# A change to a kernel

A Trainium2 kernel in raw Bass for eight cores. Each change is traced through the code before it is run; then its result is given, and at the end why.

## The inputs

From the reference program:

~~~python
D_MODEL = 1024
BATCH = 16
SEQ = 256
DEPTH = 1
DEC_BATCH = 8
DEC_SEQ = 1024
PAST_LEN = 512
GRID_W = 64
N_DIFF_HEADS = 6
DIFF_HEAD_DIM = 64
DIFF_V_DIM = 2 * DIFF_HEAD_DIM
N_FOURIER_HEADS = 4
FOURIER_HEAD_DIM = 64
D_FOURIER = N_FOURIER_HEADS * FOURIER_HEAD_DIM
D_ATTN = N_DIFF_HEADS * DIFF_V_DIM
D_MIX = D_FOURIER + D_ATTN
D_QK = N_DIFF_HEADS * 2 * DIFF_HEAD_DIM
D_IN = D_FOURIER + 2 * D_QK + D_ATTN
D_FF = 2816
CONV_W = 3
ROPE_THETA = 10000.0
EPS = 1e-6
Q_BLOCK = 128
def setup_inputs(seed: int = 0) -> dict:
    key = jax.random.key(seed)
    ks = jax.random.split(key, 26)
    f32 = jnp.float32
    def nrm(k, shape, s):
        return jax.random.normal(k, shape, f32) * s
    return {
        'x_prompt': nrm(ks[0], (BATCH, SEQ, D_MODEL), 1.0),
        'x_sample': nrm(ks[1], (DEC_BATCH, DEC_SEQ, D_MODEL), 1.0),
        'cache_k': nrm(ks[2], (DEC_BATCH, DEPTH, N_DIFF_HEADS, PAST_LEN, 2, DIFF_HEAD_DIM), 1.0),
        'cache_v': nrm(ks[3], (DEC_BATCH, DEPTH, N_DIFF_HEADS, PAST_LEN, DIFF_V_DIM), 1.0),
        'c': nrm(ks[4], (DEC_BATCH, D_MODEL), 1.0),
        'c_ctx': nrm(ks[5], (D_MODEL,), 1.0),
        'norm1_g': 1.0 + nrm(ks[6], (DEPTH, D_MODEL), 0.02),
        'norm2_g': 1.0 + nrm(ks[7], (DEPTH, D_MODEL), 0.02),
        'w_ada': nrm(ks[8], (DEPTH, D_MODEL, 6 * D_MODEL), 0.5 * D_MODEL ** -0.5),
        'b_ada': nrm(ks[9], (DEPTH, 6 * D_MODEL), 0.02),
        'w_in': nrm(ks[10], (DEPTH, D_MODEL, D_IN), D_MODEL ** -0.5),
        'q_norm_g': 1.0 + nrm(ks[11], (DEPTH, DIFF_HEAD_DIM), 0.02),
        'k_norm_g': 1.0 + nrm(ks[12], (DEPTH, DIFF_HEAD_DIM), 0.02),
        'lam_q1': nrm(ks[13], (DEPTH, DIFF_HEAD_DIM), 0.1),
        'lam_k1': nrm(ks[14], (DEPTH, DIFF_HEAD_DIM), 0.1),
        'lam_q2': nrm(ks[15], (DEPTH, DIFF_HEAD_DIM), 0.1),
        'lam_k2': nrm(ks[16], (DEPTH, DIFF_HEAD_DIM), 0.1),
        'subln_g': 1.0 + nrm(ks[17], (DEPTH, DIFF_V_DIM), 0.02),
        'w_out': nrm(ks[18], (DEPTH, D_MIX, D_MODEL), D_MIX ** -0.5),
        'w_gate': nrm(ks[19], (DEPTH, D_MODEL, D_FF), D_MODEL ** -0.5),
        'w_up': nrm(ks[20], (DEPTH, D_MODEL, D_FF), D_MODEL ** -0.5),
        'conv_w': nrm(ks[21], (DEPTH, CONV_W, D_FF), CONV_W ** -0.5),
        'conv_b': nrm(ks[22], (DEPTH, D_FF), 0.02),
        'w_down': nrm(ks[23], (DEPTH, D_FF, D_MODEL), D_FF ** -0.5),
    }
~~~

## The kernel

This version passes the check below. Parts that the changes do not touch are left out, as marked.

~~~python
import numpy as np
import ml_dtypes
import concourse.bass as bass
import concourse.mybir as mybir
from concourse.bass_utils import run_bass_kernel_spmd
from contextlib import ExitStack
F32 = mybir.dt.float32
BF16 = mybir.dt.bfloat16
AF = mybir.ActivationFunctionType
ALU = mybir.AluOpType
D = 1024
H = 6
DFF = 2816
NFC = DFF // 128
EPS = 1e-6
LAM_INIT = 0.8 - 0.6 * 1.0
NCORES = 8
NTOK = 1536
NV = 171
V_BADA, V_N1, V_N2, V_CS, V_CC, V_CW, V_CB, V_QG, V_KG, V_SG = 0, 48, 56, 64, 72, 80, 146, 168, 169, 170
def build_nc():
    nc = bass.Bass("TRN2", target_bir_lowering=False)
    def din(name, shape, dt=F32):
        return nc.dram_tensor(name, list(shape), dt, kind="ExternalInput").ap()
    def dout(name, shape, dt=F32):
        return nc.dram_tensor(name, list(shape), dt, kind="ExternalOutput").ap()
# ... lines 27 to 36 left out
    w_down = din("w_down", [8, 128, NFC, 128])
    c_bf = din("c_bf", [128, 4, 128], BF16)
    c_rope = din("c_rope", [128, 2, 1024])
    c_dftc = din("c_dftc", [128, 256], BF16)
    c_dfts = din("c_dfts", [128, 8, 2048], BF16)
    c_dftp = din("c_dftp", [128, 2, 512], BF16)
    yT = dout("yT", [128, 3, 8, 512])
    nkT = dout("nkT", [128, H, 512])
    nv = dout("nv", [2, H, 256, 128])
    es = ExitStack()
    with es:
        def sb(name, shape, dt=F32):
            return es.enter_context(nc.sbuf_tensor(name, list(shape), dt))
        def sem(name):
            return es.enter_context(nc.semaphore(name))
        ps_all = es.enter_context(nc.psum_tensor("ps_all", [128, 4096], F32))
        def bank(i, n=512, off=0):
            return ps_all[:, i * 512 + off: i * 512 + off + n]
        vec = sb("vec", [128, NV])
        cbf = sb("cbf", [128, 4, 128], BF16)
# ... lines 57 to 62 left out
        lamb = sb("lamb", [128, 256])
        epsc = sb("epsc", [128, 1])
        tmp16 = sb("tmp16", [128, 3, 16])
        dftc = sb("dftc", [128, 256], BF16)[:]
        dftp = sb("dftp", [128, 2, 512], BF16)[:]
        lamjunk = sb("lamjunk", [128, 128])
        R0 = 73728
        ARENA_BYTES = R0 + 129024
        arena = sb("arena", [128, ARENA_BYTES // 4])
        def carve(off, shape, dt=F32):
            n = 1
            for s_ in shape[1:]:
                n *= s_
            if dt == F32:
                assert off + 4 * n <= ARENA_BYTES
                ap = arena[:, off // 4: off // 4 + n]
            else:
                assert off + 2 * n <= ARENA_BYTES
                ap = arena[:, off // 4: off // 4 + n // 2].bitcast(BF16)
            if len(shape) == 3:
                ap = ap.rearrange("p (a b) -> p a b", a=shape[1])
            elif len(shape) == 4:
                ap = ap.rearrange("p (a b c) -> p a b c", a=shape[1], b=shape[2])
            return ap
        x = [carve(b * 16384, [128, 8, 512]) for b in range(3)]
        hT = carve(49152, [128, 8, NTOK], BF16)
        mixT = hT
# ... lines 90 to 94 left out
        V_own = carve(R0, [128, 12, 768], BF16)
        qT = carve(R0 + 18432, [128, 6, NTOK], BF16)
        kT_own = carve(R0 + 36864, [128, 6, NTOK], BF16)
        xfT = carve(R0 + 55296, [128, 2, NTOK], BF16)
        win_slots = [carve(R0 + 61440 + i * 8192, [128, 8, 512], BF16) for i in range(3)]
        sq_r = [carve(R0 + 86016 + i * 1024, [128, 512], BF16) for i in range(2)]
        qnb_r = [carve(R0 + 88064 + i * 1024, [128, 512], BF16) for i in range(2)]
# ... lines 102 to 107 left out
        kst_r = [carve(R0 + 118784 + i * 2048, [128, 512]) for i in range(2)]
        kT_cache = carve(R0 + 122880, [128, 6, 512], BF16)
        V_cache = carve(R0 + 61440, [128, 4, 768], BF16)
        dfts = carve(R0 + 67584, [128, 8, 2048], BF16)
        u_tok = carve(R0 + 100352, [128, 12, 512], BF16)
        E_r = [carve(R0 + 67584 + i * 2048, [128, 2, 512], BF16) for i in range(3)]
        o3 = R0 + 73728
        zcS = [carve(o3 + i * 2048, [128, 512]) for i in range(2)]; o3 += 4096
# ... lines 116 to 120 left out
        NPS = 3
# ... lines 122 to 130 left out
        NGU = 6
# ... lines 132 to 146 left out
        d_rope, d_dftc, d_dftp, d_dfts, d_vc, d_wout, d_ck = [
            sem("d_" + n) for n in ("rope", "dftc", "dftp", "dfts", "vc", "wout", "ck")]
# ... lines 149 to 166 left out
        pj_mm = sem("pj_mm")
        xf_cp = sem("xf_cp")
# ... lines 169 to 176 left out
        t2_ok = sem("t2_ok")
        qk_ok = sem("qk_ok")
        kc_ok = sem("kc_ok")
        v_mm = sem("v_mm")
# ... lines 181 to 184 left out
        fu_eva = sem("fu_eva")
        fu_evd = sem("fu_evd")
        f2_mm = sem("f2_mm")
        f2_eva = sem("f2_eva")
        f2_evd = sem("f2_evd")
        qk_mm = sem("qk_mm")
        e_ok = sem("e_ok")
        av_mm = sem("av_mm")
        ab_a = sem("ab_a")
# ... lines 194 to 222 left out
        units = []
# ... lines 224 to 227 left out
        NU = len(units)
        def q_unit(i):
            return units[i][1:] if 0 <= i < NU and units[i][0] == "q" else None
        def rope_no(u):
            return sum(1 for x_ in range(6, u) if order[x_][1] < 2)
        def rope_before(u):
            last = [x_ for x_ in range(6, u - 1) if order[x_][1] < 2 and x_ % 2 == u % 2]
            return rope_no(last[-1]) + 1 if last else 0
        def kp_no(u):
            return sum(1 for x_ in range(6, u) if order[x_][1] == 2 and order[x_][0] >= 8)
        def last_unit(g):
            return max(u for u in range(42) if order[u][0] // 4 == g)
# ... lines 240 to 242 left out
        for gi, (hh, q0, nq, p_) in enumerate(groups):
# ... lines 244 to 246 left out
        NA = len(aun)
# ... lines 248 to 274 left out
        def means_before(t, banks):
            done = [x[1] for u in range(max(0, t - 2)) for x in fin_at[u] if x[0] == "c1" and mean_bank[x[1]] in banks]
            return max(done) + 1 if done else 0
        def fin_bufs(g):
            if groups[g][2] == 256:
                s_ = g % NPS
                return zcP[0][s_], zcP[1][s_], ocP[0][s_], ocP[1][s_], ofP[s_], osqP[s_], olnP[s_]
            return zcS[0], zcS[1], ocS[0], ocS[1], ofS, osqS, olnS
        def oz_banks(g):
            if groups[g][2] == 256:
                bO, bZ = (4, 5) if g % 2 == 0 else (6, 7)
                return bank(bO, 256, 0), bank(bO, 256, 256), bank(bZ, 256, 0), bank(bZ, 256, 256)
            return bank(4), bank(5), bank(6), bank(7)
        def k_tile(g, ti):
            hh, q0, nq, p_ = groups[g]
            j = 8 + 2 * p_ + ti if nq == 256 else ti
            if nq == 512 and ti >= 8:
                return kT_cache[:, hh, (ti - 8) * 128:(ti - 7) * 128]
            return kT_own[:, hh, j * 128:(j + 1) * 128]
        def v_tile(g, ti):
            hh, q0, nq, p_ = groups[g]
            j = 8 + 2 * p_ + ti if nq == 256 else ti
            if nq == 512 and ti >= 8:
                return V_cache[:, ti - 8, hh * 128:(hh + 1) * 128]
            return V_own[:, j, hh * 128:(hh + 1) * 128]
        f2 = [(fc, [8 + 2 * p_, 9 + 2 * p_], dftp, 256, 1024 + 256 * p_, 0, 256) for p_ in range(2) for fc in range(2)] \
            + [(fc, list(range(8)), dfts, 1024, 0, c0, 512) for fc in range(2) for c0 in (0, 512)]
        def ffn_bank(f, i):
            return (6 * f + i) % 8
        def taps(ap, a, e):
            return ap[:, 1024:1536].rearrange("p (s t) -> p s t", s=2)[:, :, a:e]
        def pe_program(h):
            def ada_part(j, slots, landed, done, bk):
                for qq in range(4):
                    h.wait_ge(landed[qq], done)
                    for c2 in range(2):
                        c = 2 * qq + c2
                        for k in range(8):
                            ins = h.matmul(bank(bk, 2, 2 * c), slots[qq][:, k, c2 * 128:(c2 + 1) * 128], sT[:, k, :], start=(k == 0), stop=(k == 7))
                    ins.then_inc(ada_mm, 1)
            def sumsq1(b):
                h.wait_ge(sq1_ok, 2 * b + 2)
                for k in range(8):
                    ins = h.matmul(bank(b), ones_bf, sq1[:, k, :], start=(k == 0), stop=(k == 7))
                ins.then_inc(ss1_mm, 1)
            h.wait_ge(d_cbf, 16)
            h.wait_ge(s_pre, 3)
# ... lines 322 to 326 left out
            for t in range(NU + 4):
                d = q_unit(t - 4)
                if d and d[0] >= 2 and d[1] < 2:
# ... lines 330 to 332 left out
                    if w > 0:
                        h.wait_ge(t2_ok, w)
                    h.matmul(bank(5), perm, qnb_r[u % 2], start=True, stop=True).then_inc(rot_mm, 1)
                c_ = q_unit(t - 2)
                if c_ and c_[0] >= 2:
# ... lines 338 to 340 left out
                    if v >= 2:
                        h.wait_ge(ln_ok, v - 1)
                    h.matmul(bank(3 + u % 2), blk64, sq_r[u % 2], start=True, stop=True).then_inc(ms_mm, 1)
                if t >= NU:
                    continue
                step = units[t]
                if step[0] == "q":
# ... lines 348 to 354 left out
                    if 3 <= u < 9:
                        h.wait_ge(xf_cp, u - 2)
                    if u >= 9:
                        h.wait_ge(qn_ok, u - 8)
                    for k in range(8):
                        ins = h.matmul(bank(u % 3), win_slots[g % 3][:, k, mc * 128:(mc + 1) * 128], hT[:, k, b * 512:(b + 1) * 512],
                                       start=(k == 0), stop=(k == 7))
                    ins.then_inc(pj_mm, 1)
                else:
                    j = step[1]
# ... lines 365 to 368 left out
            for i in range(12):
# ... lines 370 to 379 left out
                for k in range(8):
                    ins = h.matmul(bank(B7), hT[:, k, i * 128:(i + 1) * 128], win_slots[1][:, k, :], start=(k == 0), stop=(k == 7))
                ins.then_inc(v_mm, 1)
            h.wait_ge(d_dftc, 16)
            h.wait_ge(xf_cp, 6)
            h.wait_ge(qn_ok, 36)
            for i in range(12):
                if i == 3:
                    h.wait_ge(v_eva, 12)
                    h.wait_ge(v_evd, 12)
                if i >= 4 and i % 2 == 0:
                    h.wait_ge(fu_eva, i // 2 - 1)
                if i >= 4 and i % 2 == 1:
                    h.wait_ge(fu_evd, i // 2 - 1)
                for fc in range(2):
                    ins = h.matmul(bank(i % 4, 256, fc * 256), xfT[:, fc, i * 128:(i + 1) * 128], dftc, start=True, stop=True)
                ins.then_inc(fu_mm, 1)
            h.wait_ge(fu_eva, 6)
            h.wait_ge(fu_evd, 6)
            h.wait_ge(d_dftp, 16)
            for n, (fc, tiles, table, ns, tok0, c0, ncol) in enumerate(f2):
                if n == 4:
                    h.wait_ge(d_dfts, 16)
                if n >= 4 and n % 2 == 0:
                    h.wait_ge(f2_evd, n // 2 - 1)
                if n >= 4 and n % 2 == 1:
                    h.wait_ge(f2_eva, n // 2 - 1)
                idx = 0
                for jl, j in enumerate(tiles):
                    for cs in range(2):
                        ins = h.matmul(bank(n % 4, ncol), u_tok[:, j, fc * 256 + cs * 128: fc * 256 + cs * 128 + 128],
                                       table[:, jl, cs * ns + c0: cs * ns + c0 + ncol], start=(idx == 0), stop=(idx == 2 * len(tiles) - 1))
                        idx += 1
                ins.then_inc(f2_mm, 1)
            def mean_of(g, u):
                nq = groups[g][2]
                h.wait_ge(f_sq, g + 1)
                if mean_bank[g] < 4:
                    h.wait_ge(e_ok, min(u + 2, NA))
                else:
                    h.wait_ge(ab_d, aun[u][0])
                    if g > 0:
                        h.wait_ge(f_ln, g)
                h.matmul(bank(mean_bank[g], nq), mean128, fin_bufs(g)[5], start=True, stop=True).then_inc(f_mm, 1)
            h.wait_ge(qk_ok, 24)
            h.wait_ge(kc_ok, 6)
            h.wait_ge(d_ck, 16)
            h.wait_ge(f2_eva, 4)
            h.wait_ge(f2_evd, 4)
            h.wait_ge(v_cast, 4)
            for t in range(NA + 2):
                if t < NA:
# ... lines 432 to 440 left out
                    h.matmul(bank(pr[0], nq), kt[0:64, :], qT[0:64, hh, q0:q0 + nq], start=True, stop=True)
                    h.matmul(bank(pr[1], nq), kt[64:128, :], qT[64:128, hh, q0:q0 + nq], start=True, stop=True).then_inc(qk_mm, 1)
                u = t - 2
                if u < 0:
# ... lines 445 to 460 left out
                E = E_r[u % 3]
# ... lines 462 to 478 left out
            def sumsq2(j):
                h.wait_ge(sq2_ok, j + 1)
                if j % 8 == 0 and j >= 16:
                    h.wait_ge(ln2_ok, j // 8 - 1)
                h.matmul(bank(4 + (j // 8) % 2), ones_bf, sq2[j % 3], start=(j % 8 == 0), stop=(j % 8 == 7)).then_inc(ss2_mm, 1)
# ... lines 484 to 513 left out
            def up_block(f, b):
                if f == 0:
                    h.wait_ge(ln2_ok, 2 if b < 2 else 3)
                elif b == 2:
                    h.wait_ge(uT_ok, 3 * (f - 1) + 1)
                for k in range(8):
                    ins = h.matmul(bank(ffn_bank(f, 3 + b)), wu_r[f % NGU][:, k, :], hT[:, k, b * 512:(b + 1) * 512], start=(k == 0), stop=(k == 7))
                ins.then_inc(u_mm, 1)
# ... lines 522 to 547 left out
        def down_bank(j):
            return (6 * NFC + j) % 8
        def act_program(h):
# ... lines 551 to 554 left out
            def rstd_of(b):
                h.wait_ge(ss1_mm, b + 1)
                h.activation(out=rstd1[b], in_=bank(b), func=AF.Ln, scale=1.0 / D, bias=epsc[:]).then_inc(ln1_ok, 1)
                h.wait_ge(ln1_ok, b + 1)
                h.activation(out=rstd1[b], in_=rstd1[b], func=AF.Exp, scale=-0.5).then_inc(rs1_ok, 1)
            def h_odd(b):
                cnd = 0 if b < 2 else 1
                h.wait_ge(xn_ok, b + 1)
                if b == 0:
                    h.wait_ge(s_G, 1)
                    h.wait_ge(ada_ev, 2)
                for k in range(5, 8):
                    h.activation(out=hT[:, k, b * 512:(b + 1) * 512], in_=xn[b][:, k, :], func=AF.Identity,
                                 scale=G1[:, k, cnd:cnd + 1], bias=mods[:, 0, k, cnd:cnd + 1]).then_inc(h_a, 1)
# ... lines 569 to 579 left out
            for t in range(NU + 4):
# ... lines 581 to 592 left out
                if s_:
                    m, b, u = s_
                    h.wait_ge(pj_mm, u + 1)
                    if m < 2:
                        h.activation(out=xfT[:, m, b * 512:(b + 1) * 512], in_=bank(u % 3), func=AF.Copy).then_inc(xf_cp, 1)
                    else:
                        v = u - 6
                        if v >= 2:
                            h.wait_ge(ms_mm, v - 1)
                        h.activation(out=sq_r[u % 2], in_=bank(u % 3), func=AF.Square).then_inc(sq_ok, 1)
                if c_ and c_[0] >= 2:
                    m, b, u = c_
                    if b < 2:
                        h.wait_ge(qn_ok, u - 5)
                        if rope_before(u) > 0:
                            h.wait_ge(rot_mm, rope_before(u))
                        h.activation(out=qnb_r[u % 2], in_=qn_r[u % 2], func=AF.Copy).then_inc(cast_ok, 1)
                    elif m >= 8:
                        h.wait_ge(qn_ok, u - 5)
                        h.activation(out=kT_own[:, m - 8, 1024:1536], in_=kst_r[(m - 8) % 2], func=AF.Copy).then_inc(kc_ok, 1)
            for i in range(12):
                B6 = 6 if i % 2 == 0 else 3
                h.wait_ge(v_mm, i + 1)
                if i < 8:
                    h.activation(out=V_own[:, i, 0:256], in_=bank(B6, 256), func=AF.Copy).then_inc(v_eva, 1)
                else:
                    if i >= 10:
                        h.wait_ge(v_cast, i - 9)
                        h.wait_ge(d_nv[i % 2], 16)
                    h.activation(out=vst_r[i % 2][:, 0:256], in_=bank(B6, 256), func=AF.Copy).then_inc(v_eva, 1)
            h.wait_ge(v_cast, 4)
            h.wait_ge(qk_ok, 24)
            for i in range(0, 12, 2):
                h.wait_ge(fu_mm, i + 1)
                h.activation(out=u_tok[:, i, :], in_=bank(i % 4), func=AF.Copy).then_inc(fu_eva, 1)
            for n, (fc, tiles, table, ns, tok0, c0, ncol) in enumerate(f2):
                if n % 2 == 1:
                    h.wait_ge(f2_mm, n + 1)
                    h.activation(out=mixT[:, fc, tok0 + c0: tok0 + c0 + ncol], in_=bank(n % 4, ncol), func=AF.Copy).then_inc(f2_eva, 1)
            def fin(what, g):
                nq = groups[g][2]
                Z0, Z1, O0, O1, OF, OSQ, OLN = fin_bufs(g)
                if what == "c1":
                    h.wait_ge(f_of, g + 1)
                    h.activation(out=OSQ, in_=OF, func=AF.Square).then_inc(f_sq, 1)
                else:
                    h.wait_ge(f_mm, g + 1)
                    h.activation(out=OLN, in_=bank(mean_bank[g], nq), func=AF.Ln, bias=epsc[:]).then_inc(f_ln, 1)
                    h.wait_ge(f_ln, g + 1)
                    h.activation(out=OLN, in_=OLN, func=AF.Exp, scale=-0.5).then_inc(f_rs, 1)
            for t in range(NA + 2):
                b_ = t - 1
                if 0 <= b_ < NA:
# ... lines 646 to 648 left out
                    E = E_r[b_ % 3]
# ... lines 650 to 660 left out
                if last:
                    Z0, Z1, O0, O1, OF, OSQ, OLN = fin_bufs(g)
                    bO0, bO1, bZ0, bZ1 = oz_banks(g)
                    h.wait_ge(av_mm, u + 1)
                    if nq == 256:
                        if g == 0:
                            h.wait_ge(f2_mm, 8)
                        if g >= NPS:
                            h.wait_ge(f_of, g - NPS + 1)
                        h.activation(out=Z0, in_=bZ0, func=AF.Ln).then_inc(fzl, 1)
# ... lines 671 to 675 left out
                    else:
                        if g >= 13:
                            h.wait_ge(f_of, g)
                        h.activation(out=Z1, in_=bZ1, func=AF.Ln).then_inc(fzl, 1)
                        h.activation(out=O0, in_=bO0, func=AF.Copy).then_inc(ab_a, 1)
                        h.wait_ge(fzl, g + 1)
                        h.activation(out=Z1, in_=Z1, func=AF.Exp, scale=-1.0).then_inc(fz, 1)
# ... lines 683 to 686 left out
            def norm2(b):
                cnd = 0 if b < 2 else 1
                h.wait_ge(ss2_mm, 8 * b + 8)
                if b == 2:
                    h.wait_ge(xn2_ok, 8)
                h.activation(out=rstd2[b % 2], in_=bank(4 + b % 2), func=AF.Ln, scale=1.0 / D, bias=epsc[:]).then_inc(ln2_ok, 1)
                h.wait_ge(ln2_ok, b + 1)
                h.activation(out=rstd2[b % 2], in_=rstd2[b % 2], func=AF.Exp, scale=-0.5).then_inc(rs2_ok, 1)
            def h2_odd(b, k):
                cnd = 0 if b < 2 else 1
                h.wait_ge(xn2_ok, 8 * b + k + 1)
                h.activation(out=hT[:, k, b * 512:(b + 1) * 512], in_=xn2[k % 2], func=AF.Identity,
                             scale=G2[:, k, cnd:cnd + 1], bias=mods[:, 3, k, cnd:cnd + 1]).then_inc(h2_a, 1)
# ... lines 700 to 725 left out
        def dve_program(h):
# ... lines 727 to 739 left out
            h.wait_ge(s_pre, 4)
            h.tensor_reduce(out=lam_t[:, 0:2], in_=lamjunk[:].rearrange("p (a b) -> p a b", a=2), axis=mybir.AxisListType.X, op=ALU.add).then_inc(s_pre, 1)
            h.wait_ge(s_cexp, 2)
            h.tensor_tensor(out=lam_t[:, 4:5], in0=lam_t[:, 2:3], in1=lam_t[:, 3:4], op=ALU.subtract).then_inc(s_pre, 1)
            h.wait_ge(s_pre, 6)
            h.tensor_scalar(out=lam_t[:, 5:6], in0=lam_t[:, 4:5], scalar1=LAM_INIT, scalar2=-1.0, op0=ALU.add, op1=ALU.mult).then_inc(s_pre, 1)
            h.tensor_scalar(out=lam_t[:, 6:7], in0=vec[:, V_SG:V_SG + 1], scalar1=1.0 - LAM_INIT, scalar2=None, op0=ALU.mult).then_inc(s_pre, 1)
            def ada_mods(g, j):
                h.wait_ge(ada_mm, 4 * g + 4)
                bk = (6, 7)[g] if g < 2 else 6 + j % 2
                h.tensor_tensor(out=mods[:, j, :, :], in0=bank(bk, 16).rearrange("p (c t) -> p c t", t=2),
                                in1=vec[:, V_BADA + j * 8:V_BADA + j * 8 + 8].unsqueeze(2).to_broadcast([128, 8, 2]), op=ALU.add).then_inc(ada_ev, 1)
            def scale_of(Gm, j, vcol, evicted):
                h.wait_ge(ada_ev, evicted)
                h.scalar_tensor_tensor(out=Gm[:], in0=mods[:, j, :, :], scalar=1.0, in1=vec[:, vcol:vcol + 8].unsqueeze(2).to_broadcast([128, 8, 2]),
                                       op0=ALU.add, op1=ALU.mult).then_inc(s_G, 1)
            def xn_of(b):
                h.wait_ge(rs1_ok, b + 1)
                h.tensor_tensor(out=xn[b], in0=x[b], in1=rstd1[b].unsqueeze(1).to_broadcast([128, 8, 512]), op=ALU.mult).then_inc(xn_ok, 1)
            def h_even(b):
                cnd = 0 if b < 2 else 1
                h.wait_ge(xn_ok, b + 1)
                for k in range(5):
                    h.tensor_scalar(out=hT[:, k, b * 512:(b + 1) * 512], in0=xn[b][:, k, :], scalar1=G1[:, k, cnd:cnd + 1],
                                    scalar2=mods[:, 0, k, cnd:cnd + 1], op0=ALU.mult, op1=ALU.add).then_inc(h_d, 1)
            xn_of(0)
            ada_mods(0, 1)
# ... lines 767 to 772 left out
            h_even(1)
            xn_of(2)
            h_even(2)
            h.wait_ge(d_rope, 16)
            for t in range(NU + 4):
                d = q_unit(t - 4)
                if d and d[0] >= 2 and d[1] < 2:
# ... lines 780 to 785 left out
                    h.wait_ge(t1_ok, w + 1)
                    h.tensor_tensor(out=qn_r[r], in0=bank(5), in1=sinT[:, b * 512:(b + 1) * 512], op=ALU.mult).then_inc(t2_ok, 1)
                    h.wait_ge(t2_ok, w + 1)
                    h.tensor_tensor(out=dst[:, hh, b * 512:(b + 1) * 512], in0=t1_r[r], in1=qn_r[r], op=ALU.add).then_inc(qk_ok, 1)
                c_ = q_unit(t - 2)
                if c_ and c_[0] >= 2:
# ... lines 792 to 802 left out
                    else:
                        w = rope_no(u)
                        if rope_before(u) > 0:
                            h.wait_ge(qk_ok, rope_before(u))
                        h.scalar_tensor_tensor(out=qn_r[r], in0=bank(u % 3), scalar=gcol, in1=ln_r[r], op0=ALU.mult, op1=ALU.mult).then_inc(qn_ok, 1)
                        h.wait_ge(qn_ok, u - 5)
                        h.tensor_tensor(out=t1_r[r], in0=qn_r[r], in1=cosT[:, b * 512:(b + 1) * 512], op=ALU.mult).then_inc(t1_ok, 1)
                if t < NU and units[t][0] == "ada":
                    ada_mods(units[t][1], units[t][1])
            for i in range(12):
                B7 = 7 if i % 2 == 0 else 4
                h.wait_ge(v_mm, i + 1)
                if i < 8:
                    h.tensor_copy(out=V_own[:, i, 256:768], in_=bank(B7)).then_inc(v_evd, 1)
# ... lines 817 to 822 left out
                    h.wait_ge(v_eva, i + 1)
                    h.tensor_copy(out=V_own[:, i, :], in_=vst).then_inc(v_cast, 1)
            scale_of(G2, 4, V_N2, 6)
            for i in range(1, 12, 2):
                h.wait_ge(fu_mm, i + 1)
                h.tensor_copy(out=u_tok[:, i, :], in_=bank(i % 4)).then_inc(fu_evd, 1)
            for n, (fc, tiles, table, ns, tok0, c0, ncol) in enumerate(f2):
                if n % 2 == 0:
                    h.wait_ge(f2_mm, n + 1)
                    h.tensor_copy(out=mixT[:, fc, tok0 + c0: tok0 + c0 + ncol], in_=bank(n % 4, ncol)).then_inc(f2_evd, 1)
            def fin2(g):
                hh, q0, nq, p_ = groups[g]
                OF, OSQ, OLN = fin_bufs(g)[4:]
                h.wait_ge(f_rs, g + 1)
                h.scalar_tensor_tensor(out=mixT[:, 2 + hh, q0:q0 + nq], in0=OF, scalar=sgs, in1=OLN, op0=ALU.mult, op1=ALU.mult).then_inc(f_ok, 1)
            def own(n):
                h.wait_ge(fo, n)
            n_fo = 0
            n_fz = 0
            for u in range(NA):
                g, ti, first, last = aun[u]
                nq = groups[g][2]
                if last:
# ... lines 846 to 855 left out
                    else:
# ... lines 857 to 868 left out
                        own(n_fo)
                    h.scalar_tensor_tensor(out=OF, in0=O1, scalar=neglam, in1=O0, op0=ALU.mult, op1=ALU.add).then_inc(f_of, 1)
                for what, g2 in fin_at[u]:
                    if what == "c2":
# ... lines 873 to 901 left out
            for f in range(NFC):
# ... lines 903 to 913 left out
                h.wait_ge(cv_ok, 4 * f + 2)
                h.scalar_tensor_tensor(out=taps(t1, 0, 255), in0=gp[:, :, 1:256], scalar=w2, in1=taps(t1, 0, 255), op0=ALU.mult, op1=ALU.add).then_inc(cv_ok, 1)
                h.wait_ge(si_ok, f + 1)
                for b in range(3):
                    h.wait_ge(u_mm, 3 * f + b + 1)
                    h.tensor_tensor(out=uT[:, f, b * 512:(b + 1) * 512], in0=t1[:, b * 512:(b + 1) * 512], in1=bank(ffn_bank(f, 3 + b)), op=ALU.mult).then_inc(uT_ok, 1)
            for j in range(24):
# ... lines 921 to 923 left out
                h.scalar_tensor_tensor(out=x[b][:, d_, :], in0=bank(down_bank(j)), scalar=mods[:, 5, d_, cnd:cnd + 1], in1=x[b][:, d_, :],
                                       op0=ALU.mult, op1=ALU.add).then_inc(y_ok, 1)
        def pool_program(h):
            def load_wa1(j):
                for qq in range(4):
                    if j == 2:
                        h.wait_ge(ada_mm, qq + 1)
                    else:
                        h.wait_ge(ada_mm, 4 * j - 4 + qq + 1)
                    h.dma_start(out=wa1[qq], in_=w_ada[4 * j + qq]).then_inc(d_wa1[qq], 16)
            def load_win(g):
                if g >= 3:
                    h.wait_ge(pj_mm, last_unit(g - 3) + 1)
                h.dma_start(out=win_slots[g % 3], in_=w_in[g]).then_inc(d_win[g % 3], 16)
            for qq in range(4):
# ... lines 939 to 951 left out
            h.dma_start(out=kT_cache, in_=ck).then_inc(d_ck, 16)
            h.wait_ge(v_mm, 12)
            h.dma_start(out=V_cache, in_=cv).then_inc(d_vc, 16)
            h.wait_ge(f2_mm, 8)
            h.wait_ge(d_nv[0], 32)
            h.wait_ge(d_nv[1], 32)
            h.wait_ge(v_cast, 4)
# ... lines 959 to 962 left out
            def load_gu(f):
                if f >= NGU:
                    h.wait_ge(u_mm, 3 * (f - NGU) + 3)
                h.dma_start(out=wg_r[f % NGU], in_=w_gate[f]).then_inc(d_gu[f % NGU], 16)
                h.dma_start(out=wu_r[f % NGU], in_=w_up[f]).then_inc(d_gu[f % NGU], 16)
# ... lines 968 to 981 left out
        def sp_program(h):
            h.dma_start(out=vec[:], in_=vecT).then_inc(d_vec, 16)
            h.dma_start(out=cbf[:], in_=c_bf).then_inc(d_cbf, 16)
            h.dma_start(out=lamb[:], in_=lamv.partition_broadcast(128)).then_inc(d_lamb, 16)
            h.dma_start(out=x[0], in_=xT[:, 0]).then_inc(d_x[0], 16)
# ... lines 987 to 990 left out
            h.wait_ge(h_a, 9)
            h.dma_start(out=ropeT, in_=c_rope).then_inc(d_rope, 16)
            h.dma_start(out=dftc, in_=c_dftc).then_inc(d_dftc, 16)
            h.dma_start(out=dftp, in_=c_dftp).then_inc(d_dftp, 16)
            for hh in range(H):
                h.wait_ge(qn_ok, kst_unit(hh) - 5)
                h.dma_start(out=nkT[:, hh, :], in_=kst_r[hh % 2]).then_inc(d_nk[hh % 2], 16)
            for ti in range(4):
                pi, tt = ti // 2, ti % 2
                h.wait_ge(v_eva, 9 + ti)
                h.wait_ge(v_evd, 9 + ti)
                h.dma_start(out=nv[pi, :, tt * 128:(tt + 1) * 128, :].rearrange("h s d -> s h d"),
                            in_=vst_r[ti % 2].rearrange("p (h d) -> p h d", d=128)).then_inc(d_nv[ti % 2], 16)
            h.wait_ge(v_mm, 12)
            h.wait_ge(qk_ok, 24)
            h.dma_start(out=dfts, in_=c_dfts).then_inc(d_dfts, 16)
            for j in range(24):
                d_, b = j // 3, j % 3
                h.wait_ge(y_ok, j + 1)
# ... lines 1010 to 1015 left out
        def kst_unit(hh):
            return order.index((8 + hh, 2))
# ... lines 1018 to 1023 left out
def _consts():
    bf = ml_dtypes.bfloat16
# ... lines 1026 to 1036 left out
    cbf = np.stack([blk, ones, mean, perm], 1).astype(bf)
# ... lines 1038 to 1041 left out
    half = d // 32
# ... lines 1043 to 1048 left out
    rope = np.stack([cosT, sinT], 1).astype(np.float32)
    dd = np.arange(64)
    a = 2 * np.pi * np.outer(dd, dd) / 64
    C = np.zeros((128, 128)); Sn = np.zeros((128, 128))
    for hh in range(2):
        C[hh * 64:(hh + 1) * 64, hh * 64:(hh + 1) * 64] = np.cos(a)
        Sn[hh * 64:(hh + 1) * 64, hh * 64:(hh + 1) * 64] = np.sin(a)
    dftc = np.concatenate([C, Sn], 1).astype(bf)
    def posdft(n):
        tt = np.arange(n)
        aa = 2 * np.pi * ((np.outer(tt, tt)) % n) / n
        sc = 1.0 / np.sqrt(n * 64.0)
        m = np.concatenate([np.cos(aa) * sc, -np.sin(aa) * sc], 1)
        return m.reshape(n // 128, 128, 2 * n).transpose(1, 0, 2).astype(bf)
    return dict(c_bf=cbf, c_rope=rope, c_dftc=dftc, c_dfts=posdft(1024), c_dftp=posdft(256))
_CACHE = {}
def _in_maps(inp):
    f = lambda a: np.ascontiguousarray(np.asarray(a, dtype=np.float32))
    cs = _consts()
    shared = dict(cs)
    def chunks(w, cols):
        w = np.asarray(w, np.float32)
        return np.ascontiguousarray(w.reshape(w.shape[0] // 128, 128, w.shape[1] // cols, cols).transpose(2, 1, 0, 3))
    shared["w_ada"] = chunks(inp["w_ada"][0], 256)
    shared["w_in"] = chunks(inp["w_in"][0], 512)
    shared["w_out"] = chunks(inp["w_out"][0], D)[0]
    shared["w_gate"] = chunks(inp["w_gate"][0], 128)
    shared["w_up"] = chunks(inp["w_up"][0], 128)
    shared["w_down"] = chunks(inp["w_down"][0], 128)
    shared["lamv"] = f(np.concatenate([inp["lam_q1"][0], inp["lam_k1"][0], inp["lam_q2"][0], inp["lam_k2"][0]])).reshape(1, 256)
    def col(v, n):
        return np.asarray(v, np.float32).reshape(n, 128).T
    maps = []
    for i in range(NCORES):
        vt = np.zeros((128, NV), np.float32)
        vt[:, V_BADA:V_BADA + 48] = col(inp["b_ada"][0], 48)
        vt[:, V_N1:V_N1 + 8] = col(inp["norm1_g"][0], 8)
        vt[:, V_N2:V_N2 + 8] = col(inp["norm2_g"][0], 8)
        vt[:, V_CS:V_CS + 8] = col(inp["c"][i], 8)
        vt[:, V_CC:V_CC + 8] = col(inp["c_ctx"], 8)
        vt[:, V_CW:V_CW + 66] = col(np.asarray(inp["conv_w"][0]).reshape(-1), 66)
        vt[:, V_CB:V_CB + 22] = col(inp["conv_b"][0], 22)
        vt[:, V_QG] = np.tile(np.asarray(inp["q_norm_g"][0], np.float32), 2)
        vt[:, V_KG] = np.tile(np.asarray(inp["k_norm_g"][0], np.float32), 2)
        vt[:, V_SG] = np.asarray(inp["subln_g"][0], np.float32)
        m = dict(shared)
        m["vecT"] = vt
        x = np.concatenate([inp["x_sample"][i], inp["x_prompt"][2 * i], inp["x_prompt"][2 * i + 1]], 0)
        m["xT"] = f(np.asarray(x).reshape(3, 512, 8, 128).transpose(3, 0, 2, 1))
        m["ck"] = f(np.asarray(inp["cache_k"][i, 0]).reshape(H, 512, 128).transpose(2, 0, 1))
        m["cv"] = f(np.asarray(inp["cache_v"][i, 0]).reshape(H, 4, 128, 128).transpose(2, 1, 0, 3).reshape(128, 4, 768))
        maps.append(m)
    return maps
# ... lines 1102 to 1115 left out
~~~

## The check

Each version is built for the chip and then run in the instruction-level simulator with its race detector on. The run must end, and the outputs must be finite and agree with the reference within bounds. A version can fail by a data race, a semaphore race, a deadlock, NaN or inf, wrong values, a read of memory that it has not written, or a refusal by the build. The simulator fills memory that was never written with NaN and refuses most reads of bytes that still belong to an earlier tile.

## Change 1, to the kernel above

~~~diff
--- before.py
+++ after.py
@@ -37,8 +37,8 @@
     w_down = din("w_down", [8, 128, NFC, 128])
     c_bf = din("c_bf", [128, 4, 128], BF16)
     c_rope = din("c_rope", [128, 2, 1024])
-    c_dftc = din("c_dftc", [128, 256], BF16)
-    c_dfts = din("c_dfts", [128, 8, 2048], BF16)
+    c_dftc = din("c_dftc", [128, 770], BF16)
+    c_dfts = din("c_dfts", [128, 4, 1024], BF16)
     c_dftp = din("c_dftp", [128, 2, 512], BF16)
     yT = dout("yT", [128, 3, 8, 512])
     nkT = dout("nkT", [128, H, 512])
@@ -63,7 +63,9 @@
         lamb = sb("lamb", [128, 256])
         epsc = sb("epsc", [128, 1])
         tmp16 = sb("tmp16", [128, 3, 16])
-        dftc = sb("dftc", [128, 256], BF16)[:]
+        dftc = sb("dftc", [128, 770], BF16)[:]
+        xh = sb("xh", [128, 2], BF16)[:]
+        uh = sb("uh", [1, 256], BF16)[:]
         dftp = sb("dftp", [128, 2, 512], BF16)[:]
         lamjunk = sb("lamjunk", [128, 128])
         R0 = 73728
@@ -95,7 +97,9 @@
         V_own = carve(R0, [128, 12, 768], BF16)
         qT = carve(R0 + 18432, [128, 6, NTOK], BF16)
         kT_own = carve(R0 + 36864, [128, 6, NTOK], BF16)
-        xfT = carve(R0 + 55296, [128, 2, NTOK], BF16)
+        eo = carve(R0 + 55296, [128, 2, 2, 512], BF16)
+        xp = carve(R0 + 59392, [128, 2, 512], BF16)
+        xf32 = carve(R0 + 36864, [128, 2, 1024])
         win_slots = [carve(R0 + 61440 + i * 8192, [128, 8, 512], BF16) for i in range(3)]
         sq_r = [carve(R0 + 86016 + i * 1024, [128, 512], BF16) for i in range(2)]
         qnb_r = [carve(R0 + 88064 + i * 1024, [128, 512], BF16) for i in range(2)]
@@ -108,8 +112,9 @@
         kst_r = [carve(R0 + 118784 + i * 2048, [128, 512]) for i in range(2)]
         kT_cache = carve(R0 + 122880, [128, 6, 512], BF16)
         V_cache = carve(R0 + 61440, [128, 4, 768], BF16)
-        dfts = carve(R0 + 67584, [128, 8, 2048], BF16)
-        u_tok = carve(R0 + 100352, [128, 12, 512], BF16)
+        dfts = carve(R0 + 77824, [128, 4, 1024], BF16)
+        u_tok = carve(R0 + 100352, [128, 8, 512], BF16)
+        bS = [carve(R0 + 108544 + i * 2048, [128, 512]) for i in range(2)]
         E_r = [carve(R0 + 67584 + i * 2048, [128, 2, 512], BF16) for i in range(3)]
         o3 = R0 + 73728
         zcS = [carve(o3 + i * 2048, [128, 512]) for i in range(2)]; o3 += 4096
@@ -187,6 +192,13 @@
         f2_mm = sem("f2_mm")
         f2_eva = sem("f2_eva")
         f2_evd = sem("f2_evd")
+        eo_ok = sem("eo_ok")
+        uh_mm = sem("uh_mm")
+        uh_ok = sem("uh_ok")
+        fs_mm = sem("fs_mm")
+        fs_b = sem("fs_b")
+        fs_t = sem("fs_t")
+        fs_ok = sem("fs_ok")
         qk_mm = sem("qk_mm")
         e_ok = sem("e_ok")
         av_mm = sem("av_mm")
@@ -297,8 +309,7 @@
             if nq == 512 and ti >= 8:
                 return V_cache[:, ti - 8, hh * 128:(hh + 1) * 128]
             return V_own[:, j, hh * 128:(hh + 1) * 128]
-        f2 = [(fc, [8 + 2 * p_, 9 + 2 * p_], dftp, 256, 1024 + 256 * p_, 0, 256) for p_ in range(2) for fc in range(2)] \
-            + [(fc, list(range(8)), dfts, 1024, 0, c0, 512) for fc in range(2) for c0 in (0, 512)]
+        f2 = [(fc, p_) for p_ in range(2) for fc in range(2)]
         def ffn_bank(f, i):
             return (6 * f + i) % 8
         def taps(ap, a, e):
@@ -382,8 +393,13 @@
                 ins.then_inc(v_mm, 1)
             h.wait_ge(d_dftc, 16)
             h.wait_ge(xf_cp, 6)
+            h.wait_ge(eo_ok, 7)
             h.wait_ge(qn_ok, 36)
-            for i in range(12):
+            h.wait_ge(t2_ok, 24)
+            for fc in range(2):
+                ins = h.matmul(ps_all[0:1, 5 * 512 + fc * 128:5 * 512 + fc * 128 + 128], xh[:, fc:fc + 1], dftc[:, 0:128], start=True, stop=True)
+            ins.then_inc(uh_mm, 1)
+            for i in range(8):
                 if i == 3:
                     h.wait_ge(v_eva, 12)
                     h.wait_ge(v_evd, 12)
@@ -392,24 +408,31 @@
                 if i >= 4 and i % 2 == 1:
                     h.wait_ge(fu_evd, i // 2 - 1)
                 for fc in range(2):
-                    ins = h.matmul(bank(i % 4, 256, fc * 256), xfT[:, fc, i * 128:(i + 1) * 128], dftc, start=True, stop=True)
+                    if i < 4:
+                        for cs in range(2):
+                            ins = h.matmul(bank(i % 4, 128, fc * 256 + cs * 128), eo[:, fc, cs, i * 128:(i + 1) * 128], dftc[:, cs * 128:(cs + 1) * 128], start=True, stop=True)
+                    else:
+                        ins = h.matmul(bank(i % 4, 256, fc * 256), xp[:, fc, (i - 4) * 128:(i - 3) * 128], dftc[:, 0:256], start=True, stop=True)
                 ins.then_inc(fu_mm, 1)
-            h.wait_ge(fu_eva, 6)
-            h.wait_ge(fu_evd, 6)
+            h.wait_ge(fu_eva, 4)
+            h.wait_ge(fu_evd, 4)
+            h.wait_ge(uh_ok, 1)
+            h.wait_ge(d_dfts, 16)
+            for fc in range(2):
+                for i in range(4):
+                    h.matmul(bank(4 + fc), u_tok[:, i, fc * 256:fc * 256 + 128], dfts[:, i, 0:512], start=(i == 0), stop=False)
+                h.matmul(bank(4 + fc), uh[0:1, fc * 128:fc * 128 + 128], dftc[0:1, 256:768], start=False, stop=True)
+                for i in range(4):
+                    h.matmul(bank(6 + fc, 511, 1), u_tok[:, i, fc * 256 + 128:fc * 256 + 256], dfts[:, i, 513:1024], start=(i == 0), stop=(i == 3))
+                for i in range(4):
+                    h.matmul(bank(6 + fc, 1, 0), u_tok[:, i, fc * 256:fc * 256 + 128], dftc[:, 768:769], start=False, stop=False, skip_group_check=True)
+                h.matmul(bank(6 + fc, 1, 0), uh[0:1, fc * 128:fc * 128 + 128], dftc[0:1, 256:257], start=False, stop=True, skip_group_check=True).then_inc(fs_mm, 1)
             h.wait_ge(d_dftp, 16)
-            for n, (fc, tiles, table, ns, tok0, c0, ncol) in enumerate(f2):
-                if n == 4:
-                    h.wait_ge(d_dfts, 16)
-                if n >= 4 and n % 2 == 0:
-                    h.wait_ge(f2_evd, n // 2 - 1)
-                if n >= 4 and n % 2 == 1:
-                    h.wait_ge(f2_eva, n // 2 - 1)
-                idx = 0
-                for jl, j in enumerate(tiles):
+            for n, (fc, p_) in enumerate(f2):
+                for jl in range(2):
                     for cs in range(2):
-                        ins = h.matmul(bank(n % 4, ncol), u_tok[:, j, fc * 256 + cs * 128: fc * 256 + cs * 128 + 128],
-                                       table[:, jl, cs * ns + c0: cs * ns + c0 + ncol], start=(idx == 0), stop=(idx == 2 * len(tiles) - 1))
-                        idx += 1
+                        ins = h.matmul(bank(n % 4, 256), u_tok[:, 4 + 2 * p_ + jl, fc * 256 + cs * 128: fc * 256 + cs * 128 + 128],
+                                       dftp[:, jl, cs * 256: cs * 256 + 256], start=(jl == 0 and cs == 0), stop=(jl == 1 and cs == 1))
                 ins.then_inc(f2_mm, 1)
             def mean_of(g, u):
                 nq = groups[g][2]
@@ -424,8 +447,10 @@
             h.wait_ge(qk_ok, 24)
             h.wait_ge(kc_ok, 6)
             h.wait_ge(d_ck, 16)
-            h.wait_ge(f2_eva, 4)
-            h.wait_ge(f2_evd, 4)
+            h.wait_ge(f2_eva, 2)
+            h.wait_ge(f2_evd, 2)
+            h.wait_ge(fs_t, 4)
+            h.wait_ge(fs_ok, 4)
             h.wait_ge(v_cast, 4)
             for t in range(NA + 2):
                 if t < NA:
@@ -594,7 +619,8 @@
                     m, b, u = s_
                     h.wait_ge(pj_mm, u + 1)
                     if m < 2:
-                        h.activation(out=xfT[:, m, b * 512:(b + 1) * 512], in_=bank(u % 3), func=AF.Copy).then_inc(xf_cp, 1)
+                        xdst = xp[:, m, :] if b == 2 else xf32[:, m, b * 512:(b + 1) * 512]
+                        h.activation(out=xdst, in_=bank(u % 3), func=AF.Copy).then_inc(xf_cp, 1)
                     else:
                         v = u - 6
                         if v >= 2:
@@ -622,13 +648,20 @@
                     h.activation(out=vst_r[i % 2][:, 0:256], in_=bank(B6, 256), func=AF.Copy).then_inc(v_eva, 1)
             h.wait_ge(v_cast, 4)
             h.wait_ge(qk_ok, 24)
-            for i in range(0, 12, 2):
+            h.wait_ge(uh_mm, 1)
+            h.activation(out=uh, in_=ps_all[0:1, 5 * 512:5 * 512 + 256], func=AF.Copy).then_inc(uh_ok, 1)
+            for i in range(0, 8, 2):
                 h.wait_ge(fu_mm, i + 1)
                 h.activation(out=u_tok[:, i, :], in_=bank(i % 4), func=AF.Copy).then_inc(fu_eva, 1)
-            for n, (fc, tiles, table, ns, tok0, c0, ncol) in enumerate(f2):
+            for fc in range(2):
+                h.wait_ge(fs_mm, fc + 1)
+                h.activation(out=bS[fc], in_=bank(6 + fc), func=AF.Copy).then_inc(fs_b, 1)
+                h.activation(out=mixT[:, fc, 0:1], in_=bank(4 + fc, 1), func=AF.Copy).then_inc(fs_t, 1)
+                h.activation(out=mixT[:, fc, 512:513], in_=bank(6 + fc, 1), func=AF.Copy).then_inc(fs_t, 1)
+            for n, (fc, p_) in enumerate(f2):
                 if n % 2 == 1:
                     h.wait_ge(f2_mm, n + 1)
-                    h.activation(out=mixT[:, fc, tok0 + c0: tok0 + c0 + ncol], in_=bank(n % 4, ncol), func=AF.Copy).then_inc(f2_eva, 1)
+                    h.activation(out=mixT[:, fc, 1024 + 256 * p_:1280 + 256 * p_], in_=bank(n % 4, 256), func=AF.Copy).then_inc(f2_eva, 1)
             def fin(what, g):
                 nq = groups[g][2]
                 Z0, Z1, O0, O1, OF, OSQ, OLN = fin_bufs(g)
@@ -664,7 +697,7 @@
                     h.wait_ge(av_mm, u + 1)
                     if nq == 256:
                         if g == 0:
-                            h.wait_ge(f2_mm, 8)
+                            h.wait_ge(f2_mm, 4)
                         if g >= NPS:
                             h.wait_ge(f_of, g - NPS + 1)
                         h.activation(out=Z0, in_=bZ0, func=AF.Ln).then_inc(fzl, 1)
@@ -773,6 +806,14 @@
             h_even(1)
             xn_of(2)
             h_even(2)
+            def fold():
+                h.wait_ge(xf_cp, 4)
+                h.tensor_copy(out=xh.unsqueeze(2), in_=xf32[:, :, 512:513]).then_inc(eo_ok, 1)
+                for cs in range(2):
+                    h.tensor_copy(out=eo[:, :, cs, 0:1], in_=xf32[:, :, 0:1]).then_inc(eo_ok, 1)
+                for fc in range(2):
+                    h.tensor_tensor(out=eo[:, fc, 0, 1:512], in0=xf32[:, fc, 1:512], in1=xf32[:, fc, 1023:512:-1], op=ALU.add).then_inc(eo_ok, 1)
+                    h.tensor_tensor(out=eo[:, fc, 1, 1:512], in0=xf32[:, fc, 1:512], in1=xf32[:, fc, 1023:512:-1], op=ALU.subtract).then_inc(eo_ok, 1)
             h.wait_ge(d_rope, 16)
             for t in range(NU + 4):
                 d = q_unit(t - 4)
@@ -807,6 +848,8 @@
                         h.scalar_tensor_tensor(out=qn_r[r], in0=bank(u % 3), scalar=gcol, in1=ln_r[r], op0=ALU.mult, op1=ALU.mult).then_inc(qn_ok, 1)
                         h.wait_ge(qn_ok, u - 5)
                         h.tensor_tensor(out=t1_r[r], in0=qn_r[r], in1=cosT[:, b * 512:(b + 1) * 512], op=ALU.mult).then_inc(t1_ok, 1)
+                if t < NU and units[t][0] == "ada" and units[t][1] == 2:
+                    fold()
                 if t < NU and units[t][0] == "ada":
                     ada_mods(units[t][1], units[t][1])
             for i in range(12):
@@ -823,13 +866,17 @@
                     h.wait_ge(v_eva, i + 1)
                     h.tensor_copy(out=V_own[:, i, :], in_=vst).then_inc(v_cast, 1)
             scale_of(G2, 4, V_N2, 6)
-            for i in range(1, 12, 2):
+            for i in range(1, 8, 2):
                 h.wait_ge(fu_mm, i + 1)
                 h.tensor_copy(out=u_tok[:, i, :], in_=bank(i % 4)).then_inc(fu_evd, 1)
-            for n, (fc, tiles, table, ns, tok0, c0, ncol) in enumerate(f2):
+            for fc in range(2):
+                h.wait_ge(fs_b, fc + 1)
+                h.tensor_tensor(out=mixT[:, fc, 1:512], in0=bank(4 + fc, 511, 1), in1=bS[fc][:, 1:512], op=ALU.add).then_inc(fs_ok, 1)
+                h.tensor_tensor(out=mixT[:, fc, 1023:512:-1], in0=bank(4 + fc, 511, 1), in1=bS[fc][:, 1:512], op=ALU.subtract).then_inc(fs_ok, 1)
+            for n, (fc, p_) in enumerate(f2):
                 if n % 2 == 0:
                     h.wait_ge(f2_mm, n + 1)
-                    h.tensor_copy(out=mixT[:, fc, tok0 + c0: tok0 + c0 + ncol], in_=bank(n % 4, ncol)).then_inc(f2_evd, 1)
+                    h.tensor_copy(out=mixT[:, fc, 1024 + 256 * p_:1280 + 256 * p_], in_=bank(n % 4, 256)).then_inc(f2_evd, 1)
             def fin2(g):
                 hh, q0, nq, p_ = groups[g]
                 OF, OSQ, OLN = fin_bufs(g)[4:]
@@ -952,7 +999,7 @@
             h.dma_start(out=kT_cache, in_=ck).then_inc(d_ck, 16)
             h.wait_ge(v_mm, 12)
             h.dma_start(out=V_cache, in_=cv).then_inc(d_vc, 16)
-            h.wait_ge(f2_mm, 8)
+            h.wait_ge(f2_mm, 4)
             h.wait_ge(d_nv[0], 32)
             h.wait_ge(d_nv[1], 32)
             h.wait_ge(v_cast, 4)
@@ -995,15 +1042,14 @@
             for hh in range(H):
                 h.wait_ge(qn_ok, kst_unit(hh) - 5)
                 h.dma_start(out=nkT[:, hh, :], in_=kst_r[hh % 2]).then_inc(d_nk[hh % 2], 16)
+            h.wait_ge(pj_mm, last_unit(2) + 1)
+            h.dma_start(out=dfts, in_=c_dfts).then_inc(d_dfts, 16)
             for ti in range(4):
                 pi, tt = ti // 2, ti % 2
                 h.wait_ge(v_eva, 9 + ti)
                 h.wait_ge(v_evd, 9 + ti)
                 h.dma_start(out=nv[pi, :, tt * 128:(tt + 1) * 128, :].rearrange("h s d -> s h d"),
                             in_=vst_r[ti % 2].rearrange("p (h d) -> p h d", d=128)).then_inc(d_nv[ti % 2], 16)
-            h.wait_ge(v_mm, 12)
-            h.wait_ge(qk_ok, 24)
-            h.dma_start(out=dfts, in_=c_dfts).then_inc(d_dfts, 16)
             for j in range(24):
                 d_, b = j // 3, j % 3
                 h.wait_ge(y_ok, j + 1)
@@ -1053,14 +1099,20 @@
     for hh in range(2):
         C[hh * 64:(hh + 1) * 64, hh * 64:(hh + 1) * 64] = np.cos(a)
         Sn[hh * 64:(hh + 1) * 64, hh * 64:(hh + 1) * 64] = np.sin(a)
-    dftc = np.concatenate([C, Sn], 1).astype(bf)
+    alt = np.where(np.arange(512) % 2 == 0, 1.0, -1.0) / 256.0
+    rows = np.concatenate([np.tile(alt, (128, 1)), alt[:128, None], np.zeros((128, 1))], 1)
+    dftc = np.concatenate([C, Sn, rows], 1).astype(bf)
+    tt = np.arange(512)
+    aa = 2 * np.pi * (np.outer(tt, tt) % 1024) / 1024
+    half = np.concatenate([np.cos(aa), -np.sin(aa)], 1) / 256.0
+    dfts = half.reshape(4, 128, 1024).transpose(1, 0, 2).astype(bf)
     def posdft(n):
         tt = np.arange(n)
         aa = 2 * np.pi * ((np.outer(tt, tt)) % n) / n
         sc = 1.0 / np.sqrt(n * 64.0)
         m = np.concatenate([np.cos(aa) * sc, -np.sin(aa) * sc], 1)
         return m.reshape(n // 128, 128, 2 * n).transpose(1, 0, 2).astype(bf)
-    return dict(c_bf=cbf, c_rope=rope, c_dftc=dftc, c_dfts=posdft(1024), c_dftp=posdft(256))
+    return dict(c_bf=cbf, c_rope=rope, c_dftc=dftc, c_dfts=dfts, c_dftp=posdft(256))
 _CACHE = {}
 def _in_maps(inp):
     f = lambda a: np.ascontiguousarray(np.asarray(a, dtype=np.float32))
~~~

### Trace

1. Hunks in order.
- `c_dftc` becomes 770 wide and `c_dfts` becomes [128, 4, 1024]. `dftc` grows and `xh`, `uh` are new, about 1.5 KB per partition in all.
- `xfT` is replaced by `eo`, `xp` and `xf32`, the last over `kT_own`. `dfts` moves to R0+77824, `u_tok` shrinks to 8 tiles, and `bS` sits at R0+108544.
- Seven semaphores are added, and `f2` shrinks to 4 entries.
- PE gains the `uh` matmuls (bank 5), folded `fu`, the `fs` groups (banks 4 to 7) and a short `f2`.
- ACT gains copies to `xp`/`xf32`, `uh`, `bS` and two mixT columns.
- DVE gains `fold()` and the add/subtract pair.
- Pool waits `f2_mm` 4; SP loads `dfts` earlier; the host tables change.

2. Sizes. `eo` is 2·2·512·2 = 4096 bytes at 55296, ending at 59392. `xp` is 2048 and ends at 61440, where `win_slots[0]` starts. `xf32` is 8192 bytes at 36864, inside `kT_own`. `dfts` is 8192 bytes, 77824 to 86016, exactly `win_slots[2]`. `u_tok` is 8192 bytes, ending at 108544, and `bS` fills 108544 to 112640, the tail of the old `u_tok`. No carve leaves the arena.

3. Is `win_slots[2]` dead when `dfts` arrives? D_IN is 2560, so five groups of 512; slot 2 receives only g = 2. SP waits `pj_mm >= last_unit(2) + 1`, which covers its last reader. The later fin buffers over this region are held by `f2_mm` 4, issued after the fs matmuls, and MATMULs complete in program order. That placement holds.

4. Does `fold` read `xf32` after it is written? It waits `xf_cp` 4. This covers both m for b = 0 and 1 if the first six units run b-major; the definition of `order` is left out, so this stays unproved either way. Its counts are 1 + 2 + 4 = 7, matching `eo_ok` 7. Later kT writes by DVE come behind it, each after DVE's own wait for `t2_ok` `w + 1`, an increment that DVE issues after `fold`, and the ACT write to `kT_own` waits a later `qn_ok`, provided the ada 2 unit precedes the k units, which is also in omitted lines.

5. Slices: `1:512` has 511 elements and `1023:512:-1` runs 1023 down to 513, also 511, pairing s with 1024−s. Slot 0 of `eo` gets x[0]; for the odd part it meets sin 0 = 0. Token 512 goes through `xh`, and its cosine row is (−1)^t/256. The scale 1/sqrt(1024·64) is 1/256. The values look right.

6. `dftc` width: 128 + 128 + 512 + 1 + 1 = 770. Columns 256:768 are `alt`, and 768 is `alt[:128]`, valid for every 128-row tile because 128 is even. Column 256 is +1/256, correct for t = 512.

7. Do the groups in bank 6+fc damage each other? The sine group's first matmul starts at column 1. The Trainium skill's PSUM page states that `first_mm` clears written-bits over the whole 2 KiB bank in the quadrants written. Column 0 is thus clear, its first `start=False` matmul overwrites, and the next three plus the K = 1 one add. Column 0 is separate from 1 to 511, so the sums survive. `skip_group_check` is given for these.

8. `uh` on bank 5: the earlier reader is the rope product, `in0=bank(5)`, covered by `t2_ok` 24 (12 m times 2 b). V uses banks 3, 4, 6 and 7. The fs matmuls into bank 5 wait `uh_ok` 1, after the ACT read. Banks 4, 6 and 7 are released at `v_eva` 12 and `v_evd` 12, waited at i == 3. The `uh` matmul that closes the group in bank 4+fc is K = 1, M = 128, N = 512, which fits one bank.

9. fs eviction for fc = 0. PE reaches `fs_mm` 1. ACT runs `out=bS[fc], in_=bank(6 + fc)` with `fs_b` += 1, then immediately `out=mixT[:, fc, 0:1], in_=bank(4 + fc, 1)`. DVE is released by `fs_b >= 1` and starts `in0=bank(4 + fc, 511, 1)`. Is the ACT read of bank 4 ordered with the DVE reads of bank 4? The increment sits on the `bS` copy, before the column copy. DVE never waits `fs_t`; ACT does not wait `fs_ok`. Only PE waits `fs_t` 4 and `fs_ok` 4, far later.

10. So ACT reads column 0 of bank 4 while DVE reads columns 1 to 511 of it, all 128 partitions, both released by the same event. Disjoint columns do not help: the PSUM page says two different engines on one bank and quadrant collide, ScalarE read with VectorE read included, and different bytes do not matter. For fc = 1 the same pair meets on bank 5. The column-512 copy reads bank 6+fc, which DVE does not touch, so that one is clean.

11. Does the rest of the kernel keep readers apart? V eviction gives ACT banks 6/3 and DVE 7/4, and `u_tok` and `f2` alternate banks by parity. The new pair breaks that pattern, with nothing closing it.

12. Pool: `f2_mm` 4 releases the load after it. PE's short f2 groups do not wait `fs_b` or `fs_ok`, so DVE may still be reading `bS[1]` then. Previously the bytes of `bS` were `u_tok`, read only by PE, and `f2_mm` 8 covered them. If the output weights lie over 108544 to 112640 this is a second race; their address and lines 959 to 962 are left out, so it remains only possible.

13. Deadlock check: ACT waits `uh_mm` 1, and PE reaches it after `eo_ok`, `xf_cp` and `t2_ok`, all from earlier loops. `fu_eva` 4 and `fu_evd` 4 match four tiles each; `f2_eva` and `f2_evd` end at 2; `fs_t` ends at 4 and `fs_ok` at 4. No cycle appears.

14. Weighing: the arithmetic, counts and layout hold where printed. The unordered ACT and DVE accesses to banks 4 and 5 hang on no omitted line and exist on every schedule, with the possible `bS` overwrite behind them, of the same class. The forecast is a PSUM bank conflict at the fs eviction, reported as a data race. The remaining doubt is whether the check counts two reads as a conflict.

Verdict before the run: it fails with a data race (chance of passing: 15 in 100).

### Result

The version failed with a data race.

~~~text
PsumBankConflict: PSUM bank conflict (core 0): DVE READ(ps_all) and the earlier Activation READ(ps_all) both use PSUM bank 4, partitions 0-31, and nothing orders them: the earlier instruction is Activation instruction #186 and engine DVE is only synchronized with Activation instructions through #185.
Prior Instruction I-5698 : ACT Activation out=[dt.bfloat16@arena_set+24576:[[101376, 128], [1, 1]]] in=[dt.float32@ps_all_set+2048:[[4096, 128], [1, 1]], 0, 1, 0] func=ActivationFunctionType.Copy  update:S[fs_t]++1
Current Instruction I-7161 : DVE TensorTensor out=[dt.bfloat16@arena_set+24577:[[101376, 128], [1, 511]]] in=[dt.float32@ps_all_set+2049:[[4096, 128], [1, 511]], dt.float32@arena_set+45569:[[50688, 128], [1, 511]]] op=AluOpType.add  update:S[fs_ok]++1
~~~

## Trying a fix

Steps 9 and 10 found it: Activation #186 is the column-0 copy with `fs_t`, while `fs_b` reaches DVE only through #185, the `bS` copy; #186 and DVE's add both read bank 4. DVE must wait for that column copy. Step 12's likely `bS` overwrite needs Pool to wait for `fs_ok`.

~~~diff
--- before.py
+++ after.py
@@ -872,4 +872,5 @@
             for fc in range(2):
                 h.wait_ge(fs_b, fc + 1)
+                h.wait_ge(fs_t, 2 * fc + 1)
                 h.tensor_tensor(out=mixT[:, fc, 1:512], in0=bank(4 + fc, 511, 1), in1=bS[fc][:, 1:512], op=ALU.add).then_inc(fs_ok, 1)
                 h.tensor_tensor(out=mixT[:, fc, 1023:512:-1], in0=bank(4 + fc, 511, 1), in1=bS[fc][:, 1:512], op=ALU.subtract).then_inc(fs_ok, 1)
@@ -1001,4 +1002,5 @@
             h.dma_start(out=V_cache, in_=cv).then_inc(d_vc, 16)
             h.wait_ge(f2_mm, 4)
+            h.wait_ge(fs_ok, 4)
             h.wait_ge(d_nv[0], 32)
             h.wait_ge(d_nv[1], 32)
~~~

`fs_t` reads 1 after the bank 4 column copy and 3 after the bank 5 one, so DVE starts each pair behind them. ACT needs nothing from `fs_ok`, and DVE reaches 4 without Pool's later loads, so no cycle forms. The column-512 copy stays on bank 6 or 7, away from DVE. The remaining risk is a fault hidden by the first, chiefly the left-out `order` around `fold` or the early `dfts` load. Chance of passing: 83 in 100.

The patched version passed the check.

The run confirms that ordering the two readers clears the reported fault in the simulator; the patched version was not run on a chip. It cures it, giving up the overlap of DVE's first add with ACT's column copy. "DVE must wait for that column copy" is too strong: ACT could instead wait for DVE's two reads of the bank, through `fs_ok`, before that copy. Step 12 called the `bS` overwrite only possible, not likely. Pool's wait for `fs_ok` 4 rests on left-out lines; no run tested it alone.

## Why change 1 failed

The rule comes from the PSUM page of the Trainium skill and from the message: two engines may not be in one bank and quadrant at once, read against read and disjoint columns included. Before the change each `f2` bank had one evicting engine, chosen by `n % 2`, so no such pair arose there.

A chip would be harmed if the reads overlap: the page measured ScalarE-read against VectorE-read as raising `PSUM_COLLISION` and returning wrong data.

The trace in hindsight. Steps 9 and 10 decided it, and they hold. The result settles the closing doubt of step 14: two reads do count as a conflict. Fc = 1 on bank 5 has the same shape, but the message shows only bank 4; the patched version orders both.

Step 12's second suspicion, Pool released by `f2_mm` 4 while DVE may still read `bS`, rested on left-out lines. The patched version adds `h.wait_ge(fs_ok, 4)` after that wait, which would close it; whether it would have raced without it was not run. Steps 4 and 12 leaned on omitted code and said so.

To carry over. When two engines access one PSUM bank and quadrant, check that the later one waits for a semaphore incremented by the earlier one's last access there, or by an instruction ordered after that access, reads included, even for a single column.
